# A change to a kernel

A Trainium2 kernel in raw Bass. Each change is traced through the code before it is run; then its result is given, and at the end why.

## The inputs

From the reference program:

~~~python
D_MODEL = 1024
BATCH = 1
SEQ = 512
DEPTH = 2
D_PLE = 256
D_MIX = D_MODEL
ATTN_WIDTH = D_MIX // 2
N_DIFF_HEADS = 4
DIFF_V_DIM = ATTN_WIDTH // N_DIFF_HEADS
DIFF_QK_DIM = DIFF_V_DIM // 2
CONV_WIDTH = D_MIX - ATTN_WIDTH
N_CONV_GROUPS = 8
CONV_GROUP_DIM = CONV_WIDTH // N_CONV_GROUPS
CONV_K = 3
D_IN = 3 * ATTN_WIDTH + 3 * CONV_WIDTH
D_FF = 2816
Q_BLOCK = 128
EPS = 1e-6
kernel_name = "hymba_diffattn_shortconv_macaron_ple"
_drawn_inputs = setup_inputs
def setup_inputs(seed: int = 0) -> dict:
    key = jax.random.key(seed)
    ks = iter(jax.random.split(key, 32))
    def nrm(shape, scale):
        return jax.random.normal(next(ks), shape, jnp.float32) * scale
    def gain(shape):
        return 1.0 + nrm(shape, 0.01)
    return {
        "x": nrm((BATCH, SEQ, D_MODEL), 1.0),
        "p": nrm((DEPTH, BATCH, SEQ, D_PLE), 1.0),
        "ffn1_norm": gain((DEPTH, D_MODEL)),
        "ffn1_w_gate": nrm((DEPTH, D_MODEL, D_FF), D_MODEL ** -0.5),
        "ffn1_w_up": nrm((DEPTH, D_MODEL, D_FF), D_MODEL ** -0.5),
        "ffn1_w_down": nrm((DEPTH, D_FF, D_MODEL), D_FF ** -0.5),
        "mix_norm": gain((DEPTH, D_MODEL)),
        "w_in": nrm((DEPTH, D_MODEL, D_IN), D_MODEL ** -0.5),
        "q_norm": gain((DEPTH, DIFF_QK_DIM)),
        "k_norm": gain((DEPTH, DIFF_QK_DIM)),
        "lambda_q1": nrm((DEPTH, DIFF_QK_DIM), 0.1),
        "lambda_k1": nrm((DEPTH, DIFF_QK_DIM), 0.1),
        "lambda_q2": nrm((DEPTH, DIFF_QK_DIM), 0.1),
        "lambda_k2": nrm((DEPTH, DIFF_QK_DIM), 0.1),
        "attn_out_norm": gain((DEPTH, DIFF_V_DIM)),
        "conv_w": nrm((DEPTH, CONV_K, CONV_WIDTH), CONV_K ** -0.5),
        "conv_b": nrm((DEPTH, CONV_WIDTH), 0.01),
        "conv_out_norm": gain((DEPTH, CONV_WIDTH)),
        "w_out": nrm((DEPTH, D_MIX, D_MODEL), D_MIX ** -0.5),
        "ffn2_norm": gain((DEPTH, D_MODEL)),
        "ffn2_w_gate": nrm((DEPTH, D_MODEL, D_FF), D_MODEL ** -0.5),
        "ffn2_w_up": nrm((DEPTH, D_MODEL, D_FF), D_MODEL ** -0.5),
        "ffn2_w_down": nrm((DEPTH, D_FF, D_MODEL), D_FF ** -0.5),
        "ple_norm": gain((DEPTH, D_MODEL)),
        "ple_w_gate": nrm((DEPTH, D_MODEL, D_MODEL), D_MODEL ** -0.5),
        "ple_w_proj": nrm((DEPTH, D_PLE, D_MODEL), D_PLE ** -0.5),
    }
def setup_inputs(seed=0):
    import zlib
    import numpy as np
    out = dict(_drawn_inputs(seed))
    spreads = {}
    factors = {'ffn1_norm': 7.353,
     'mix_norm': 3.337,
     'q_norm': 8.0,
     'k_norm': 8.0,
     'lambda_k1': 3.253,
     'attn_out_norm': 64.0,
     'conv_b': 57.368,
     'conv_out_norm': 62.807,
     'ffn2_norm': 8.0,
     'ple_norm': 64.0}
    for name, (base, spread) in spreads.items():
        noise = np.random.default_rng([zlib.crc32(name.encode()), seed]).standard_normal(out[name].shape)
        drawn = base * np.exp(spread * noise) if base else spread * noise
        out[name] = __import__('jax').numpy.asarray(drawn.astype(out[name].dtype))
    for name, factor in factors.items():
        out[name] = (out[name] * factor).astype(out[name].dtype)
    return out
~~~

## The kernel

This version passes the check below. Parts that the changes do not touch are left out, as marked.

~~~python
from contextlib import ExitStack
import math
import numpy as np
import concourse.bass as bass
from concourse import mybir
P = 128
T = 512
D = 1024
KD = D // P
D_FF = 2816
LAYERS = 2
D_PLE = 256
KP = D_PLE // P
HEADS = 4
QK = 64
EPS = 1e-6
PARTS = (12, 10)
assert sum(PARTS) * P == D_FF
PLE_BLOCKS = KD + KP
MIX = ([(k, 0) for k in "qkv"] + [(k, 1) for k in "qkv"] + [(k, 0) for k in "chb"]
       + [(k, 2) for k in "qkv"] + [(k, 1) for k in "chb"] + [(k, 3) for k in "qkv"]
       + [(k, 2) for k in "chb"] + [(k, 3) for k in "chb"])
COLUMN = {"q": 0, "k": 4, "v": 8, "b": 12, "c": 16, "h": 20}
FFN_CHUNKS = sum(2 * f + KD for f in PARTS)
AT_FFN = (0, FFN_CHUNKS + len(MIX) + KD)
AT_MIX = FFN_CHUNKS
AT_OUT = AT_MIX + len(MIX)
AT_PLE = AT_FFN[1] + FFN_CHUNKS
CHUNKS = AT_PLE + KD
RAW = 4
BLOCKS = max(PARTS)
G_FFN1, G_MIX, G_FFN2, G_PLE = (KD * s for s in range(4))
G_Q = 4 * KD
G_K = G_Q + 1
G_O = G_K + 1
G_CB = G_O + 1
G_CN = G_CB + 4
G_CW = G_CN + 4
GAINS = G_CW + 12
RESID = 4
NORMS = RESID + 4 * HEADS
def lambda_init(layer):
    return 0.8 - 0.6 * math.exp(-0.3 * layer)
def mix_hooks():
    places = []
    def put(chunk, block, task, head):
        places.append((chunk, block, len(places), task, head))
    for h in range(HEADS):
        b = MIX.index(("q", h))
        if h == 0:
            norms = ((2, 1), (2, 5), (2, 6), (3, 2))
        else:
            norms = ((1, 5), (2, 3), (2, 4), (3, 1))
        for (c, k), task in zip(norms, ("q_sum", "q_spread", "k_sum", "k_spread")):
            put(b + c, k, task, h)
        a = b + 3 + (h == 1)
        for i, (c, k) in enumerate([(0, 6), (1, 2), (2, 2), (3, 2)]):
            put(a + c, k, "score", (h, i))
            put(a + c + 1, 0, "weigh", (h, i))
            put(a + c + 1, 4, "turn", (h, i))
        put(a + 2, 3, "v_turn", h)
        put(a + 4, 7, "attend", h)
        put(a + 5, 3, "o_sum", h)
        put(a + 5, 7, "o_spread", h)
        c = MIX.index(("c", h))
        if c + 3 < len(MIX):
            put(c + 3, 7, "c_sum", h)
            put(c + 4, 4, "c_spread", h)
        else:
            put(c + 3, 4, "c_sum", h)
            put(c + 3, 6, "c_spread", h)
    hooks = {}
    for chunk, block, _, task, head in sorted(places):
        hooks.setdefault(chunk, []).append((block, task, head))
    return hooks
HOOKS = mix_hooks()
_ORDER = [(t[0], h) for c in sorted(HOOKS) for _, t, h in HOOKS[c] if t.endswith("_sum")]
_SPREADS = [(t[0], h) for c in sorted(HOOKS) for _, t, h in HOOKS[c] if t.endswith("_spread")]
assert _ORDER == _SPREADS and len(_ORDER) == 4 * HEADS
NORM_AT = {name: 2 + i for i, name in enumerate(_ORDER)}
RESID_AT = (0, 1, NORMS - 2, NORMS - 1)
Y_AT = {name: i for i, name in enumerate(n for n in _ORDER if n[0] in "oc")}
CONV_STEPS = 4
def build(nc, w_gu, w_down, w_mix, w_out, w_ple, x_in, p_in, vec_in, lam_in, out):
    f32, f32r = mybir.dt.float32, mybir.dt.float32r
    ALU, ACT, AX = mybir.AluOpType, mybir.ActivationFunctionType, mybir.AxisListType
    ctx = ExitStack()
    with ctx:
        def sb(name, cols, dt=f32):
            return ctx.enter_context(nc.sbuf_tensor(name, [P, cols], dt))
        def bank(name, banks=1):
            return ctx.enter_context(nc.psum_tensor(name, [P, banks * T], f32))
        def sem(name):
            return ctx.enter_context(nc.semaphore(name))
        x = sb("x", KD * T)
        h_hi, h_lo = sb("h_hi", KD * T, f32r), sb("h_lo", KD * T, f32r)
        a_hi, a_lo = sb("a_hi", BLOCKS * T, f32r), sb("a_lo", BLOCKS * T, f32r)
        raw = [sb(f"raw{s}", BLOCKS * P) for s in range(RAW)]
        w_hi = [sb(f"w_hi{s}", BLOCKS * P, f32r) for s in range(2)]
        w_lo = [sb(f"w_lo{s}", BLOCKS * P, f32r) for s in range(2)]
        p_hi, p_lo = sb("p_hi", KP * T, f32r), sb("p_lo", KP * T, f32r)
        rstd = sb("rstd", T)
        square_sum = sb("square_sum", T)
        square = sb("square", T)
        std, inv = sb("std", 8), sb("inv", 8)
        inv_wide = sb("inv_wide", T)
        tmp_a, tmp_b, tmp_c, tmp_d = (sb(f"tmp_{c}", T) for c in "abcd")
        q_t = [sb(f"q_t{s}", T) for s in range(2)]
        k_t = [sb(f"k_t{s}", T) for s in range(2)]
        v_t = sb("v_t", T)
        v_rows = [sb(f"v_rows{s}", T) for s in range(2)]
        exps = sb("exps", 2 * T)
        diff_at = [0, P, 3 * P, 6 * P]
        diff = sb("diff", 10 * P)
        diff_t = sb("diff_t", 4 * T)
        square_x = [square, diff_t[:, 0:T]]
        o_t = sb("o_t", T)
        u_pad = sb("u_pad", T + 2)
        row_top, row_max, row_sum, row_inv = (sb(f"row_{s}", 2) for s in ("top", "max", "sum", "inv"))
        ident, causal = sb("ident", P), sb("causal", P)
        ones2, halves = sb("ones2", 2), sb("halves", 2)
        eps = sb("eps", 1)
        vecs, gain = sb("vecs", LAYERS * GAINS), sb("gain", GAINS)
        lam_vecs = diff[:, 0:LAYERS * 4 * QK]
        lam_prod = o_t[:, 0:LAYERS * 2 * QK]
        lam_sum, lam_exp = sb("lam_sum", LAYERS * 2), sb("lam_exp", LAYERS * 2)
        neg_lam, neg_lam_now = sb("neg_lam", LAYERS), sb("neg_lam_now", 1)
        p_raw = exps
        acc = [bank(f"acc{s}") for s in range(2)]
# ... lines 130 to 155 left out
        conv_step, conv_done = sem("conv_step"), sem("conv_done")
        y_hi_done, y_lo_done = sem("y_hi_done"), sem("y_lo_done")
        p_hi_done, p_lo_done = sem("p_hi_done"), sem("p_lo_done")
        sigmoid_done, gated = sem("sigmoid_done"), sem("gated")
        def tile(t, k, n=1):
            return t[:, k * T:(k + n) * T]
        def dyn(t, k):
            return t[:, bass.ds(k * T, T)]
        def inner(l, f, part, t):
            return (2 * l + f) * sum(PARTS) + sum(PARTS[:part]) + t
        def ahead(turn, j):
            return (turn, j + 2) if j < 2 else (turn + 1, j - 2)
        block = ctx.enter_context(nc.Block())
        @block.sync
        def _(sp):
            def load(slot, src):
                sp.dma_start(raw[slot][:, 0:src.shape[-1]], src).then_inc(raw_loaded[slot], 16)
            def load_section(l, at, count, source):
                with sp.Fori(0, count // RAW) as i:
                    for j in range(RAW):
                        sp.wait_ge(lo_split, l * CHUNKS + at + RAW * i + j - RAW + 1)
                        load(j, source(RAW * i + j))
            sp.dma_start(vecs[:, :], vec_in).then_inc(consts_loaded, 16)
            sp.dma_start(lam_vecs[:, :], lam_in.partition_broadcast(P)).then_inc(consts_loaded, 16)
            for k in range(KD):
                sp.dma_start(tile(x, k), x_in[:, k * T:(k + 1) * T]).then_inc(x_loaded[k], 16)
            sp.sem_inc(p_loaded, 16)
            for semaphore in raw_loaded:
                sp.sem_inc(semaphore, 16 * CHUNKS // RAW)
            with sp.Fori(1, LAYERS + 1) as l:
                sp.wait_ge(p_lo_done, l)
                sp.wait_ge(diff_ready, l * 4 * HEADS)
                sp.dma_start(p_raw[:, :], p_in[l - 1, :, :]).then_inc(p_loaded, 16)
                for f in range(2):
# ... lines 190 to 196 left out
                    if f == 0:
                        load_section(l, AT_MIX, len(MIX), lambda n: w_mix[l - 1, n, :, :])
                        load_section(l, AT_OUT, KD, lambda n: w_out[l - 1, n, :, :])
                load_section(l, AT_PLE, KD, lambda n: w_ple[l - 1, n, :, :])
            for k in range(KD):
                sp.wait_ge(x_done, LAYERS * KD + k + 1)
                sp.dma_start(out[:, k * T:(k + 1) * T], tile(x, k)).then_inc(out_stored, 16)
            sp.wait_ge(out_stored, 16 * KD)
        @block.gpsimd
# ... lines 206 to 222 left out
        CONSTS = 7
        @block.tensor
        def _(pe):
            def passes(to, k, slot, right_hi, right_lo, start, stop):
                hi, lo = w_hi[slot][:, k * P:(k + 1) * P], w_lo[slot][:, k * P:(k + 1) * P]
                pe.matmul(to, hi, right_lo, start=start, stop=False)
                pe.matmul(to, hi, right_hi, start=False, stop=False)
                return pe.matmul(to, lo, right_hi, start=False, stop=stop)
            def group(l, turn, j, right, blocks, tile_ready=None, hooks=()):
# ... lines 232 to 235 left out
                for k in range(blocks):
                    if tile_ready:
                        tile_ready(k)
                    ins = passes(acc[j % 2][:, :], k, j % 2, tile(right[0], k), tile(right[1], k),
                                 k == 0, k == blocks - 1)
                    if k == blocks - 1:
# ... lines 242 to 244 left out
            def column_sums(nu, of, which, ready, count):
                pe.wait_ge(ready, count)
                pe.wait_ge(std_done, nu)
                for j in range(4):
                    ins = pe.matmul(sums[:, 2 * j:2 * j + 2], of[:, j * P:(j + 1) * P], which[:, :],
                                    start=True, stop=True)
                ins.then_inc(sums_done, 1)
            def spread_factors(nu):
                pe.wait_ge(wide_done, nu + 1)
                pe.wait_ge(norm_used, nu)
                for j in range(4):
                    ins = pe.transpose(spread[:, j * P:(j + 1) * P], inv_wide[:, j * P:(j + 1) * P], ident[:, :])
                ins.then_inc(spread_done, 1)
            def resid_hooks(l, s):
                nu = l * NORMS + RESID_AT[s]
                return ([(KD - 1,
                          lambda: column_sums(nu, square_sum, ones2, sq_x_added, (l * RESID + s + 1) * (KD - 1)))],
                        [(5, lambda: spread_factors(nu))])
            def h_ready(l, s):
                return lambda k: pe.wait_ge(h_lo_done, (l * RESID + s) * KD + k + 1)
            def section(l, turn, turns, right, blocks, ready=None, hooks=((), ())):
                if ready:
                    for j in range(4):
                        group(l, turn, j, right, blocks, tile_ready=ready if j == 0 else None,
                              hooks=hooks[j] if j < 2 else ())
                with pe.Fori(1 if ready else 0, turns) as i:
                    for j in range(4):
                        group(l, turn + i, j, right, blocks)
            def ffn(l, f):
                turn = AT_FFN[f] // 4
                for part, tiles in enumerate(PARTS):
                    if part == 0:
                        section(l, turn, tiles // 2, (h_hi, h_lo), KD, ready=h_ready(l, 2 * f),
                                hooks=resid_hooks(l, 2 * f))
                    else:
                        section(l, turn, tiles // 2, (h_hi, h_lo), KD)
                    turn += tiles // 2
                    section(l, turn, KD // 4, (a_hi, a_lo), tiles,
                            ready=lambda k: pe.wait_ge(a_lo_done, inner(l, f, part, k) + 1))
                    turn += KD // 4
            def mix_task(l, task, head):
                h, i = head if isinstance(head, tuple) else (head, 0)
                c = l * HEADS + h
                e = 4 * c + i
                s = h % 2
                if task.endswith("_sum"):
                    at = NORM_AT[task[0], h]
                    column_sums(l * NORMS + at, square, ones2 if task == "o_sum" else halves,
                                square_done, l * 4 * HEADS + at - 2 + 1)
                elif task.endswith("_spread"):
                    spread_factors(l * NORMS + NORM_AT[task[0], h])
                elif task == "v_turn":
                    pe.wait_ge(drained, l * CHUNKS + AT_MIX + MIX.index(("v", h)) + 1)
                    pe.wait_ge(o_ready, c)
                    for j in range(4):
                        ins = pe.transpose(values[:, j * P:(j + 1) * P], v_t[:, j * P:(j + 1) * P], ident[:, :])
                    ins.then_inc(v_turned, 1)
                elif task == "score":
                    pe.wait_ge(norm_used, l * NORMS + NORM_AT["k", h] + 1)
                    pe.wait_ge(exp_done, e)
                    n = P * (i + 1)
                    for m in range(2):
                        rows = slice(QK * m, QK * (m + 1))
                        ins = pe.matmul(scores[:, m * T:m * T + n], q_t[s][rows, i * P:(i + 1) * P],
                                        k_t[s][rows, 0:n], start=True, stop=True)
                    ins.then_inc(scores_done, 1)
                elif task == "turn":
                    pe.wait_ge(diff_ready, e + 1)
                    pe.wait_ge(diff_t_ready, e)
                    for j in range(i + 1):
                        at = diff_at[i] + j * P
                        ins = pe.transpose(turned[:, j * P:(j + 1) * P], diff[:, at:at + P], ident[:, :])
                    ins.then_inc(turn_done, 1)
                elif task == "attend":
                    pe.wait_ge(v_rows_ready, c + 1)
                    pe.wait_ge(diff_t_ready, 4 * c + 4)
                    for j in range(4):
                        ins = pe.matmul(values[:, j * P:T], v_rows[s][:, j * P:(j + 1) * P],
                                        diff_t[:, j * T + j * P:(j + 1) * T], start=j == 0, stop=j == 3)
                    ins.then_inc(attended, 1)
            def mixer_hooks(l, c):
                return [(k, lambda task=task, head=head: mix_task(l, task, head)) for k, task, head in HOOKS.get(c, [])]
            def mixer(l):
                resid = resid_hooks(l, 1)
                for c in range(len(MIX)):
                    group(l, (AT_MIX + c) // 4, c % 4, (h_hi, h_lo), KD,
                          tile_ready=h_ready(l, 1) if c == 0 else None,
                          hooks=resid[c] if c < 2 else mixer_hooks(l, c))
            def project(l):
                def y_ready(k):
                    pe.wait_ge(y_lo_done, l * 2 * HEADS + Y_AT[("o", k) if k < HEADS else ("c", k - HEADS)] + 1)
                section(l, AT_OUT // 4, KD // 4, (a_hi, a_lo), KD, ready=y_ready,
                        hooks=[mixer_hooks(l, len(MIX) + j) for j in range(2)])
            def embed(l):
                def both(turn, j, **how):
                    m = 4 * (turn - AT_PLE // 4) + j
                    pe.wait_ge(lo_split, l * CHUNKS + 4 * turn + j + 1)
                    pe.wait_ge(gated, l * KD + m - 1)
                    if isinstance(m, int) and m == 0:
                        pe.wait_ge(exp_done, (l + 1) * 4 * HEADS)
                        pe.wait_ge(p_lo_done, l + 1)
                    for k in range(KP):
                        passes(scores[:, (j % 2) * T:(j % 2 + 1) * T], KD + k, j % 2, tile(p_hi, k), tile(p_lo, k),
                               k == 0, k == KP - 1)
                    group(l, turn, j, (h_hi, h_lo), KD, **how)
                resid = resid_hooks(l, 3)
                for j in range(4):
                    both(AT_PLE // 4, j, tile_ready=h_ready(l, 3) if j == 0 else None, hooks=resid[j] if j < 2 else ())
                with pe.Fori(1, KD // 4) as i:
                    for j in range(4):
                        both(AT_PLE // 4 + i, j)
            pe.wait_ge(consts_ready, CONSTS)
            for semaphore, count in (
                (group_done, CHUNKS),
                (sums_done, NORMS),
                (spread_done, NORMS),
                (v_turned, HEADS),
                (scores_done, 4 * HEADS),
                (turn_done, 4 * HEADS),
                (attended, HEADS),
            ):
                pe.sem_inc(semaphore, count)
            with pe.Fori(1, LAYERS + 1) as l:
                ffn(l, 0)
                mixer(l)
                project(l)
                ffn(l, 1)
                embed(l)
        @block.scalar
        def _(act):
            def split(l, turn, j, blocks):
                w = blocks * P
                act.wait_ge(raw_loaded[j], 16 * (l * (CHUNKS // RAW) + turn + 1))
                act.activation(w_hi[j % 2][:, 0:w], raw[j][:, 0:w], ACT.Copy).then_inc(hi_split, 1)
            def result(l, turn, j):
                act.wait_ge(group_done, l * CHUNKS + 4 * turn + j + 1)
            def square_tile(l, s, k):
                if k == 0:
                    act.wait_ge(std_done, l * NORMS + RESID_AT[s])
                elif k > 2:
                    act.wait_ge(sq_x_added, (l * RESID + s) * (KD - 1) + k - 2)
                to = square_sum if k == 0 else square_x[k % 2]
                act.activation(to[:, :], tile(x, k), ACT.Square).then_inc(sq_x_done, 1)
            def hi_tile(k, gain_at):
                act.activation(tile(h_hi, k), tile(x, k), ACT.Copy,
                               scale=gain[:, gain_at + k:gain_at + k + 1]).then_inc(h_hi_done, 1)
            def norm_tile(l, s, k, gain_at):
                hi_tile(k, gain_at)
                square_tile(l, s, k)
            def take_std(nu, width):
                act.wait_ge(sums_done, nu + 1)
                act.wait_ge(inv_done, nu)
                act.activation(std[:, :], sums[:, 0:8], ACT.Sqrt, scale=1.0 / width,
                               bias=eps[:, 0:1]).then_inc(std_done, 1)
            def resid_norm(l, s):
                nu = l * NORMS + RESID_AT[s]
                take_std(nu, D)
                act.wait_ge(spread_done, nu + 1)
                act.activation(rstd[:, :], spread[:, :], ACT.Copy).then_inc(norm_used, 1)
            def ffn(l, f):
                turn = AT_FFN[f] // 4
                for part, tiles in enumerate(PARTS):
                    def two_tiles(i, blocks_next=KD, norm=False):
                        for half in range(2):
                            t = inner(l, f, part, 2 * i + half)
                            gate, up = 2 * half, 2 * half + 1
                            result(l, turn + i, gate)
                            split(l, *ahead(turn + i, gate), blocks_next if half else KD)
                            if norm and half == 0:
                                resid_norm(l, 2 * f)
                            act.wait_ge(drained, l * CHUNKS + 4 * (turn + i) + gate + 1)
                            act.wait_ge(inner_done, t)
                            act.activation(tmp_b[:, :], tmp_a[:, :], ACT.Silu).then_inc(silu_done, 1)
                            result(l, turn + i, up)
                            split(l, *ahead(turn + i, up), blocks_next if half else KD)
                            act.wait_ge(inner_done, t + 1)
                            act.activation(dyn(a_hi, 2 * i + half), tmp_d[:, :], ACT.Copy).then_inc(a_hi_done, 1)
                    if part == 0:
                        two_tiles(0, norm=True)
                    with act.Fori(1 if part == 0 else 0, tiles // 2 - 1) as i:
                        two_tiles(i)
                    two_tiles(tiles // 2 - 1, blocks_next=tiles)
                    turn += tiles // 2
                    after = KD if part == 0 or f == 0 else PLE_BLOCKS
                    for m in range(KD):
                        at, j = turn + m // 4, m % 4
                        result(l, at, j)
                        split(l, *ahead(at, j), tiles if m < KD - 2 else after)
                        if part == 1:
                            act.wait_ge(drained, l * CHUNKS + 4 * at + j + 1)
                            norm_tile(l, 2 * f + 1, m, G_MIX if f == 0 else G_PLE)
                    turn += KD // 4
            def take_square(l, kind, h, of):
                act.wait_ge(sums_done, l * NORMS + NORM_AT[kind, h])
                act.activation(square[:, :], of[:, :], ACT.Square).then_inc(square_done, 1)
            def mix_task(l, task, head):
                h, i = head if isinstance(head, tuple) else (head, 0)
                c = l * HEADS + h
                e = 4 * c + i
                s = h % 2
                if task.endswith("_sum"):
                    take_std(l * NORMS + NORM_AT[task[0], h], P if task == "o_sum" else QK)
                elif task in ("o_spread", "c_spread"):
                    act.wait_ge(norm_used, l * NORMS + NORM_AT[task[0], h] + 1)
                    act.activation(tile(a_hi, h + (HEADS if task == "c_spread" else 0)), tmp_d[:, :],
                                   ACT.Copy).then_inc(y_hi_done, 1)
                elif task == "v_turn":
                    act.wait_ge(v_turned, c + 1)
                    act.activation(v_rows[s][:, :], values[:, :], ACT.Copy).then_inc(v_rows_ready, 1)
                elif task == "score":
                    n = P * (i + 1)
                    act.wait_ge(max_ready, e + 1)
                    act.wait_ge(diff_ready, e)
                    if (h, i) == (0, 0):
                        act.wait_ge(p_lo_done, l + 1)
                    for m in range(2):
                        ins = act.activation(exps[:, m * T:m * T + n], scores[:, m * T:m * T + n], ACT.Exp,
                                             scale=QK ** -0.5, bias=row_max[:, m:m + 1],
                                             accum_out=row_sum[:, m:m + 1])
                    ins.then_inc(exp_done, 1)
                elif task == "turn":
                    act.wait_ge(turn_done, e + 1)
                    act.wait_ge(attended, c)
                    act.activation(diff_t[:, :].rearrange("p (j q) -> p j q", q=T)[:, 0:i + 1, i * P:(i + 1) * P],
                                   turned[:, 0:(i + 1) * P].rearrange("p (j q) -> p j q", q=P),
                                   ACT.Copy).then_inc(diff_t_ready, 1)
                elif task == "attend":
                    act.wait_ge(attended, c + 1)
                    if h:
                        act.wait_ge(norm_used, l * NORMS + NORM_AT["o", h - 1] + 1)
                    act.activation(o_t[:, :], values[:, :], ACT.Copy).then_inc(o_ready, 1)
                    act.wait_ge(o_ready, c + 1)
                    take_square(l, "o", h, o_t)
            def mixer(l):
                for c, (kind, h) in enumerate(MIX):
                    turn, j = (AT_MIX + c) // 4, c % 4
                    result(l, turn, j)
                    split(l, *ahead(turn, j), KD)
                    if c == 0:
                        resid_norm(l, 1)
                    if kind in "qk":
                        act.wait_ge(drained, l * CHUNKS + AT_MIX + c + 1)
                        take_square(l, kind, h, (q_t if kind == "q" else k_t)[h % 2])
                    if kind == "b":
                        act.wait_ge(conv_done, l * HEADS + h + 1)
                        take_square(l, "c", h, tmp_c)
                    for _, task, head in HOOKS.get(c + 1, []):
                        mix_task(l, task, head)
            def project(l):
                for m in range(KD):
                    turn, j = (AT_OUT + m) // 4, m % 4
                    result(l, turn, j)
                    split(l, *ahead(turn, j), KD)
                    for _, task, head in HOOKS.get(len(MIX) + m + 1, []):
                        mix_task(l, task, head)
                    act.wait_ge(drained, l * CHUNKS + AT_OUT + m + 1)
                    norm_tile(l, 2, m, G_FFN2)
            def embed(l):
                for m in range(KD):
                    turn, j = (AT_PLE + m) // 4, m % 4
                    result(l, turn, j)
                    if m < KD - 2:
                        split(l, *ahead(turn, j), PLE_BLOCKS)
                    if m == 0:
                        resid_norm(l, 3)
                    else:
                        next_square(l, m - 1)
                    act.wait_ge(drained, l * CHUNKS + AT_PLE + m + 1)
                    act.wait_ge(gated, l * KD + m)
                    act.activation(tmp_b[:, :], tmp_a[:, :], ACT.Sigmoid).then_inc(sigmoid_done, 1)
            def next_square(l, k):
                act.wait_ge(x_done, l * KD + k + 1)
                square_tile(l + 1, 0, k)
# ... lines 518 to 541 left out
            act.wait_ge(x_loaded[KD - 1], 16)
            with act.Fori(1, LAYERS + 1) as l:
                act.wait_ge(group_done, l * CHUNKS)
                split(l, 0, 0, KD)
# ... lines 546 to 559 left out
        def _(dve):
            def split(l, turn, j, blocks):
                w = blocks * P
                dve.wait_ge(hi_split, l * CHUNKS + 4 * turn + j + 1)
                dve.wait_ge(raw_loaded[j], 16 * (l * (CHUNKS // RAW) + turn + 1))
                dve.tensor_tensor(w_lo[j % 2][:, 0:w], raw[j][:, 0:w],
                                  w_hi[j % 2][:, 0:w].bitcast(f32), ALU.subtract).then_inc(lo_split, 1)
            def result(l, turn, j):
                dve.wait_ge(group_done, l * CHUNKS + 4 * turn + j + 1)
            def scaled(l, turn, j, to):
                dve.tensor_tensor(to, acc[j % 2][:, :], rstd[:, :], ALU.mult).then_inc(drained, 1)
                return l * CHUNKS + 4 * turn + j + 1
            def into_x(l, turn, j, m, factor):
                dve.scalar_tensor_tensor(out=tile(x, m), in0=acc[j % 2][:, :], scalar=factor, in1=tile(x, m),
                                         op0=ALU.mult, op1=ALU.add).then_inc(drained, 1)
            def add_squares(l, s, k):
                if k:
                    dve.wait_ge(sq_x_done, (l * RESID + s) * KD + k + 1)
                    if k > 1:
                        dve.wait_ge(sq_x_added, (l * RESID + s) * (KD - 1) + k - 1)
                    dve.tensor_tensor(square_sum[:, :], square_sum[:, :], square_x[k % 2][:, :],
                                      ALU.add).then_inc(sq_x_added, 1)
            def lo_tile(l, s, k, gain_at):
                dve.wait_ge(h_hi_done, (l * RESID + s) * KD + k + 1)
                dve.scalar_tensor_tensor(out=tile(h_lo, k), in0=tile(x, k),
                                         scalar=gain[:, gain_at + k:gain_at + k + 1],
                                         in1=tile(h_hi, k).bitcast(f32), op0=ALU.mult,
                                         op1=ALU.subtract).then_inc(h_lo_done, 1)
            def norm_tile(l, s, k, gain_at):
                lo_tile(l, s, k, gain_at)
                add_squares(l, s, k)
            def take_inv(nu):
                dve.wait_ge(std_done, nu + 1)
                dve.wait_ge(wide_done, nu)
                dve.reciprocal(inv[:, :], std[:, :]).then_inc(inv_done, 1)
                dve.wait_ge(inv_done, nu + 1)
                dve.wait_ge(spread_done, nu)
                dve.tensor_copy(inv_wide[:, :].rearrange("p (c d) -> p c d", d=QK),
                                inv[:, :].unsqueeze(2).broadcast_to([P, 8, QK])).then_inc(wide_done, 1)
            def resid_norm(l, s):
                take_inv(l * NORMS + RESID_AT[s])
                dve.wait_ge(norm_used, l * NORMS + RESID_AT[s] + 1)
            def ffn(l, f):
                turn = AT_FFN[f] // 4
                for part, tiles in enumerate(PARTS):
                    def two_tiles(i, blocks_next=KD, norm=False):
                        for half in range(2):
                            t = inner(l, f, part, 2 * i + half)
                            gate, up = 2 * half, 2 * half + 1
                            result(l, turn + i, gate)
                            split(l, *ahead(turn + i, gate), blocks_next if half else KD)
                            if norm and half == 0:
                                resid_norm(l, 2 * f)
                            dve.wait_ge(silu_done, t)
                            scaled(l, turn + i, gate, tmp_a[:, :])
                            result(l, turn + i, up)
                            split(l, *ahead(turn + i, up), blocks_next if half else KD)
                            count = scaled(l, turn + i, up, tmp_c[:, :])
                            dve.wait_ge(drained, count)
                            dve.wait_ge(silu_done, t + 1)
                            dve.wait_ge(a_hi_done, t)
                            dve.tensor_tensor(tmp_d[:, :], tmp_b[:, :], tmp_c[:, :], ALU.mult).then_inc(inner_done, 1)
                            dve.wait_ge(inner_done, t + 1)
                            dve.wait_ge(a_hi_done, t + 1)
                            dve.tensor_tensor(dyn(a_lo, 2 * i + half), tmp_d[:, :],
                                              dyn(a_hi, 2 * i + half).bitcast(f32), ALU.subtract).then_inc(a_lo_done, 1)
                    if part == 0:
                        two_tiles(0, norm=True)
                    with dve.Fori(1 if part == 0 else 0, tiles // 2 - 1) as i:
                        two_tiles(i)
                    two_tiles(tiles // 2 - 1, blocks_next=tiles)
                    turn += tiles // 2
                    after = KD if part == 0 or f == 0 else PLE_BLOCKS
                    for m in range(KD):
                        at, j = turn + m // 4, m % 4
                        result(l, at, j)
                        split(l, *ahead(at, j), tiles if m < KD - 2 else after)
                        into_x(l, at, j, m, 0.5)
                        if part == 1:
                            dve.wait_ge(drained, l * CHUNKS + 4 * at + j + 1)
                            norm_tile(l, 2 * f + 1, m, G_MIX if f == 0 else G_PLE)
                    turn += KD // 4
            def link(l, h, step, ins):
                ins.then_inc(conv_step, 1)
                dve.wait_ge(conv_step, (l * HEADS + h) * CONV_STEPS + step + 1)
            def convolve(l, h):
                taps = [gain[:, G_CW + 4 * t + h:G_CW + 4 * t + h + 1] for t in range(3)]
                link(l, h, 0, dve.tensor_tensor(u_pad[:, 2:T + 2], tmp_a[:, :], tmp_b[:, :], ALU.mult))
                link(l, h, 1, dve.tensor_scalar(tmp_c[:, :], u_pad[:, 2:T + 2], taps[2],
                                                gain[:, G_CB + h:G_CB + h + 1], ALU.mult, ALU.add))
                for t in (1, 0):
                    link(l, h, 3 - t, dve.scalar_tensor_tensor(out=tmp_c[:, :], in0=u_pad[:, t:T + t], scalar=taps[t],
                                                               in1=tmp_c[:, :], op0=ALU.mult, op1=ALU.add))
            def norm_out(l, kind, h, of, gain_at):
                y = l * 2 * HEADS + Y_AT[kind, h]
                k = h + (HEADS if kind == "c" else 0)
                nu = l * NORMS + NORM_AT[kind, h]
                dve.wait_ge(spread_done, nu + 1)
                dve.wait_ge(y_hi_done, y)
                if kind == "o":
                    dve.wait_ge(o_ready, l * HEADS + h + 1)
                else:
                    dve.wait_ge(conv_done, l * HEADS + h + 1)
                dve.scalar_tensor_tensor(out=tmp_d[:, :], in0=of[:, :], scalar=gain_at, in1=spread[:, :],
                                         op0=ALU.mult, op1=ALU.mult).then_inc(norm_used, 1)
                dve.wait_ge(norm_used, nu + 1)
                dve.wait_ge(y_hi_done, y + 1)
                dve.tensor_tensor(tile(a_lo, k), tmp_d[:, :], tile(a_hi, k).bitcast(f32),
                                  ALU.subtract).then_inc(y_lo_done, 1)
            def row_maxima(l, h, i):
                e = 4 * (l * HEADS + h) + i
                n = P * (i + 1)
                both = scores[:, :].rearrange("p (m k) -> p m k", m=2)
                dve.wait_ge(scores_done, e + 1)
                dve.wait_ge(exp_done, e)
                dve.tensor_tensor(both[:, :, i * P:n], both[:, :, i * P:n],
                                  causal[:, :].unsqueeze(1).broadcast_to([P, 2, P]), ALU.add).then_inc(masked, 1)
                dve.wait_ge(masked, e + 1)
                dve.tensor_reduce(row_top[:, :], both[:, :, 0:n], AX.X, ALU.max).then_inc(max_done, 1)
                dve.wait_ge(max_done, e + 1)
                dve.tensor_scalar(row_max[:, :], row_top[:, :], -(QK ** -0.5), None, ALU.mult).then_inc(max_ready, 1)
            def weigh(l, h, i):
                e = 4 * (l * HEADS + h) + i
                n = P * (i + 1)
                dve.wait_ge(exp_done, e + 1)
                dve.reciprocal(row_inv[:, :], row_sum[:, :]).then_inc(inv_step, 1)
                dve.wait_ge(inv_step, 2 * e + 1)
                dve.tensor_tensor(row_inv[:, 1:2], row_inv[:, 1:2], neg_lam_now[:, :], ALU.mult).then_inc(inv_step, 1)
                dve.wait_ge(inv_step, 2 * e + 2)
                dve.wait_ge(turn_done, e - 3)
                to = diff[:, diff_at[i]:diff_at[i] + n]
                dve.tensor_scalar(to, exps[:, 0:n], row_inv[:, 0:1], None, ALU.mult).then_inc(diff_step, 1)
                dve.wait_ge(diff_step, e + 1)
                dve.scalar_tensor_tensor(out=to, in0=exps[:, T:T + n], scalar=row_inv[:, 1:2], in1=to,
                                         op0=ALU.mult, op1=ALU.add).then_inc(diff_ready, 1)
            def mix_task(l, task, head):
                h, i = head if isinstance(head, tuple) else (head, 0)
                if task.endswith("_sum"):
                    take_inv(l * NORMS + NORM_AT[task[0], h])
                elif task in ("q_spread", "k_spread"):
                    of, g = (q_t[h % 2], G_Q) if task == "q_spread" else (k_t[h % 2], G_K)
                    dve.wait_ge(spread_done, l * NORMS + NORM_AT[task[0], h] + 1)
                    dve.scalar_tensor_tensor(out=of[:, :], in0=of[:, :], scalar=gain[:, g:g + 1],
                                             in1=spread[:, :], op0=ALU.mult, op1=ALU.mult).then_inc(norm_used, 1)
                elif task == "o_spread":
                    norm_out(l, "o", h, o_t, gain[:, G_O:G_O + 1])
                elif task == "c_spread":
                    norm_out(l, "c", h, tmp_c, gain[:, G_CN + h:G_CN + h + 1])
                elif task == "score":
                    row_maxima(l, h, i)
                elif task == "weigh":
                    weigh(l, h, i)
            def mixer(l):
                for c, (kind, h) in enumerate(MIX):
                    turn, j = (AT_MIX + c) // 4, c % 4
                    result(l, turn, j)
                    split(l, *ahead(turn, j), KD)
                    if c == 0:
                        resid_norm(l, 1)
                    if kind in "qk":
                        dve.wait_ge(scores_done, 4 * (l * HEADS + h - 1))
                    if kind == "v":
                        dve.wait_ge(v_turned, l * HEADS + h)
                    to = {"q": q_t[h % 2], "k": k_t[h % 2], "v": v_t, "c": tmp_a, "h": tmp_b, "b": tmp_b}[kind]
                    count = scaled(l, turn, j, to[:, :])
                    if kind == "h":
                        dve.wait_ge(drained, count)
                        convolve(l, h)
                    if kind == "b":
                        dve.wait_ge(drained, count)
                        dve.tensor_tensor(tmp_c[:, :], tmp_c[:, :], tmp_b[:, :], ALU.mult).then_inc(conv_done, 1)
                    for _, task, head in HOOKS.get(c + 1, []):
                        mix_task(l, task, head)
            def project(l):
                for m in range(KD):
                    turn, j = (AT_OUT + m) // 4, m % 4
                    result(l, turn, j)
                    split(l, *ahead(turn, j), KD)
                    for _, task, head in HOOKS.get(len(MIX) + m + 1, []):
                        mix_task(l, task, head)
                    into_x(l, turn, j, m, 1.0)
                    dve.wait_ge(drained, l * CHUNKS + AT_OUT + m + 1)
                    norm_tile(l, 2, m, G_FFN2)
            def embed(l):
                for m in range(KD):
                    turn, j = (AT_PLE + m) // 4, m % 4
                    result(l, turn, j)
                    if m < KD - 2:
                        split(l, *ahead(turn, j), PLE_BLOCKS)
                    if m == 0:
                        resid_norm(l, 3)
                    dve.wait_ge(sigmoid_done, l * KD + m)
                    scaled(l, turn, j, tmp_a[:, :])
                    dve.wait_ge(sigmoid_done, l * KD + m + 1)
                    dve.tensor_tensor(tmp_c[:, :], scores[:, (j % 2) * T:(j % 2 + 1) * T], tmp_b[:, :],
                                      ALU.mult).then_inc(gated, 1)
                    dve.wait_ge(gated, l * KD + m + 1)
                    dve.tensor_tensor(tile(x, m), tile(x, m), tmp_c[:, :], ALU.add).then_inc(x_done, 1)
                    if m:
                        add_squares(l + 1, 0, m - 1)
# ... lines 760 to 765 left out
            dve.wait_ge(lam_exp_ready, 1)
            for l in range(LAYERS):
                lam, g = neg_lam[:, l:l + 1], vecs[:, l * GAINS + G_O:l * GAINS + G_O + 1]
                dve.tensor_tensor(lam, lam_exp[:, 2 * l + 1:2 * l + 2], lam_exp[:, 2 * l:2 * l + 1],
# ... lines 770 to 772 left out
                dve.tensor_scalar(g, g, 1.0 - lambda_init(l), None, ALU.mult).then_inc(gain_scaled, 1)
            dve.wait_ge(setup_step, 2 + 2 * LAYERS)
            dve.wait_ge(gain_scaled, LAYERS)
            dve.wait_ge(consts_ready, CONSTS)
            for semaphore, count in (
# ... lines 778 to 792 left out
                (diff_ready, 4 * HEADS),
                (conv_step, HEADS * CONV_STEPS),
                (conv_done, HEADS),
                (y_lo_done, 2 * HEADS),
                (p_lo_done, 1),
                (gated, KD),
                (gain_ready, 2),
            ):
                dve.sem_inc(semaphore, count)
            for k in range(KD - 1):
                dve.wait_ge(x_loaded[k], 16)
                add_squares(1, 0, k)
            dve.wait_ge(x_loaded[KD - 1], 16)
            with dve.Fori(1, LAYERS + 1) as l:
                dve.wait_ge(h_hi_done, l * RESID * KD)
                dve.tensor_copy(gain[:, :], vecs[:, bass.ds((l - 1) * GAINS, GAINS)]).then_inc(gain_ready, 1)
                dve.tensor_copy(neg_lam_now[:, :], neg_lam[:, bass.ds(l - 1, 1)]).then_inc(gain_ready, 1)
                dve.wait_ge(gain_ready, 2 * l + 2)
                dve.wait_ge(x_done, l * KD)
                dve.wait_ge(group_done, l * CHUNKS)
                split(l, 0, 0, KD)
                for k in range(KD):
                    lo_tile(l, 0, k, G_FFN1)
                    if k == KD // 2:
                        add_squares(l, 0, KD - 1)
                split(l, 0, 1, KD)
                dve.wait_ge(p_hi_done, l + 1)
                dve.tensor_tensor(p_lo[:, :], p_raw[:, :], p_hi[:, :].bitcast(f32), ALU.subtract).then_inc(p_lo_done, 1)
                ffn(l, 0)
                mixer(l)
                project(l)
                ffn(l, 1)
                embed(l)
def blocked(w, tiles_in):
    lead = w.shape[:-2]
    w = w.reshape(*lead, tiles_in, P, w.shape[-1] // P, P)
    n = len(lead)
    w = w.transpose(*range(n), n + 2, n + 1, n, n + 3)
    return np.ascontiguousarray(w.reshape(*lead, w.shape[n], P, tiles_in * P))
def columns(v):
    return v.reshape(LAYERS, -1, P).transpose(0, 2, 1)
def kernel(**inputs):
    import concourse.bacc as bacc
    from concourse.bass_utils import run_bass_kernel_spmd as run
    a = {name: np.asarray(v) for name, v in inputs.items()}
    arrays = {}
    gate_up = []
    for f in ("ffn1", "ffn2"):
        g, u = (blocked(a[f"{f}_w_{s}"], KD) for s in ("gate", "up"))
        gate_up.append(np.stack([g, u], axis=2).reshape(LAYERS, -1, P, KD * P))
    arrays["w_gu"] = np.stack(gate_up, axis=1)
    row = 0
    for part, tiles in enumerate(PARTS):
        arrays[f"w_down{part}"] = np.stack(
            [blocked(a[f"{f}_w_down"][:, row:row + tiles * P], tiles) for f in ("ffn1", "ffn2")], axis=1)
        row += tiles * P
    w_in = blocked(a["w_in"], KD)
    arrays["w_mix"] = np.stack([w_in[:, COLUMN[kind] + h] for kind, h in MIX], axis=1)
    arrays["w_out"] = blocked(a["w_out"], KD)
    arrays["w_ple"] = np.concatenate([blocked(a["ple_w_gate"], KD), blocked(a["ple_w_proj"], KP)], axis=-1)
    arrays["x_in"] = a["x"].reshape(T, KD, P).transpose(2, 1, 0).reshape(P, KD * T)
    arrays["p_in"] = a["p"].reshape(LAYERS, T, KP, P).transpose(0, 3, 2, 1).reshape(LAYERS, P, KP * T)
    vec = [columns(a[n]) for n in ("ffn1_norm", "mix_norm", "ffn2_norm", "ple_norm")]
    vec += [columns(np.tile(a[n], (1, 2))) for n in ("q_norm", "k_norm")]
    vec += [columns(a[n]) for n in ("attn_out_norm", "conv_b", "conv_out_norm")]
    vec.append(columns(a["conv_w"]))
    vec = np.concatenate(vec, axis=2)
    arrays["vec_in"] = vec.transpose(1, 0, 2).reshape(P, LAYERS * GAINS)
    arrays["lam_in"] = np.stack([a[f"lambda_{s}"] for s in ("q1", "k1", "q2", "k2")], axis=1).reshape(-1)
    arrays = {name: np.ascontiguousarray(v) for name, v in arrays.items()}
    nc = bacc.Bacc("TRN2", target_bir_lowering=False, num_devices=1)
    dram = {name: nc.dram_tensor(name, v.shape, mybir.dt.from_np(v.dtype), kind="ExternalInput").ap()
            for name, v in arrays.items()}
    out = nc.dram_tensor("out", (P, KD * T), mybir.dt.float32, kind="ExternalOutput").ap()
    downs = [dram.pop(f"w_down{part}") for part in range(len(PARTS))]
    build(nc, w_down=downs, out=out, **dram)
    got = run(nc, [arrays], core_ids=[0]).results[0]["out"]
    return np.ascontiguousarray(got.reshape(P, KD, T).transpose(2, 1, 0)).reshape(1, T, D)
~~~

## The check

Each version is built for the chip and then run in the instruction-level simulator with its race detector on. The run must end, and the outputs must be finite and agree with the reference within bounds. A version can fail by a data race, a semaphore race, a deadlock, NaN or inf, wrong values, a read of memory that it has not written, or a refusal by the build. The simulator fills memory that was never written with NaN and refuses most reads of bytes that still belong to an earlier tile.

## Change 1, to the kernel above

~~~diff
--- before.py
+++ after.py
@@ -57,11 +57,11 @@
         for i, (c, k) in enumerate([(0, 6), (1, 2), (2, 2), (3, 2)]):
             put(a + c, k, "score", (h, i))
             put(a + c + 1, 0, "weigh", (h, i))
-            put(a + c + 1, 4, "turn", (h, i))
+            put(a + c + 2, 1, "turn", (h, i))
         put(a + 2, 3, "v_turn", h)
-        put(a + 4, 7, "attend", h)
-        put(a + 5, 3, "o_sum", h)
-        put(a + 5, 7, "o_spread", h)
+        put(a + 5, 3, "attend", h)
+        put(a + 5, 7, "o_sum", h)
+        put(a + 6, 4, "o_spread", h)
         c = MIX.index(("c", h))
         if c + 3 < len(MIX):
             put(c + 3, 7, "c_sum", h)
~~~

### Trace

1. The diff, hunk by hunk (one hunk, in `mix_hooks`).
   - `turn` moves from `(a+c+1, 4)` to `(a+c+2, 1)`: `diff`, `turned`, `diff_t`, `turn_done`, `diff_t_ready`.
   - `attend` moves from `(a+4, 7)` to `(a+5, 3)`: `values`, `o_t`, `square`, `attended`, `o_ready`.
   - `o_sum` moves from `(a+5, 3)` to `(a+5, 7)`: `sums`, `std`, `inv`, `inv_wide`.
   - `o_spread` moves from `(a+5, 7)` to `(a+6, 4)`: `spread`, `tmp_d`, `a_hi`, `a_lo`, `y_lo_done`.

2. Positions. MIX is q0 k0 v0, q1 k1 v1, c0 h0 b0, q2 k2 v2, c1 h1 b1, q3 k3 v3, c2 h2 b2, c3 h3 b3 (24 chunks). So b = 0, 3, 9, 15 and a = 3, 7, 12, 18. New `turn` chunks are 5-8, 9-12, 14-17, 20-23. `attend` is at (8,3), (12,3), (17,3), (23,3). `o_sum` is at block 7 of 8, 12, 17, 23. `o_spread` is at block 4 of 9, 13, 18, 24.

3. Do the asserts hold? Sums: q0 k0 q1 k1 o0 c0 q2 k2 o1 c1 q3 k3(17,4) o2(17,7) c2(21,7) o3(23,7) c3(24,4). Spreads: q3(17,3), k3(18,1), o2(18,4), c2(22,4), o3(24,4), c3(24,6). At (24,4), o3's spread has the lower index and sorts before c3's sum. The lists match, with 16 entries. `NORM_AT` now puts k3 before o2; `Y_AT` stays o0 c0 o1 c1 o2 c2 o3 c3, so o3 is 6.

4. Can a later `weigh` overwrite `diff` before its delayed turn? Head 1's first weigh is at (8,0), before head 0's last turn at (8,1). It writes `diff_at[0]`; the last turn reads from `diff_at[3]`. The same slot is covered by `dve.wait_ge(turn_done, e - 3)`. Closed.

5. Does `diff_t` survive until `attend`? Head 1's turn 0 is at (9,1), head 0's attend at (8,3), and ACT holds the copy by `act.wait_ge(attended, c)`. `pe.wait_ge(diff_t_ready, e)` protects `turned`. `values` is protected by `pe.wait_ge(o_ready, c)` at v_turn and `v_rows_ready` at attend.

6. Does the k3/o2 swap stall chunk 17? ACT at c=16 squares k3, then runs attend for o2, whose `take_square` waits `sums_done` past k3. PE issues k3's sums at (17,4) with that square ready. DVE's o2 `take_inv` waits for k3's spread at (18,1). Chunk 18's split and chunk 16's drain precede DVE's hooks at c=16, so those printed dependencies allow PE to get there. k3's spread needs q3's `norm_used`, issued earlier on DVE. No cycle appears.

7. Are hooks of chunk 24 serviced? ACT and DVE take `HOOKS.get(24)` at c=23 in `mixer`; PE takes `mixer_hooks(l, len(MIX) + j)` with j=0 in `project`. All three do.

8. Does PE reach hook (24,4)? `project` passes `ready=y_ready` to j=0, and `group` calls `tile_ready(k)` before block k's `passes`. For k=3 the wait is `y_lo_done >= l*8 + Y_AT["o",3] + 1`; with l=1 that is 8+6+1 = 15.
   - k=0 needs 9, k=1 needs 11, k=2 needs 13: o0, o1 and o2 supply these.
   - After the initial 8, o0 c0 o1 c1 o2 c2 bring the semaphore to 14.
   - The fifteenth count comes from `norm_out(l, "o", 3, ...)`, which first executes `dve.wait_ge(spread_done, nu + 1)`.
   - That increment is made by `spread_factors` for o3, now a block 4 hook of this same chunk.
   - PE is parked at block 3, ahead of that hook in its own program.

9. Can anything else supply the count? c3's `y_lo_done` is later on DVE, behind the same wait, and also needs PE hooks (24,4) and (24,6). ACT waits in o3's spread task for `norm_used`, which DVE has not issued. Before the change, o3's spread was at (23,7), so block 3 found its data; c3's spread at block 6 precedes `y_ready(7)`. The hook call inside `group` is partly left out, but the printed lines leave no place between block 3's wait and its matmuls, and a block 4 hook belongs to a later block.

10. Remaining place: `square_x[1]` lies in `diff_t`, rewritten by `norm_tile` in `project`. Attend of head 3 at (23,3) has finished before ACT's `attended` wait and following copy, so that reuse is ordered.

11. Forecast: the moves up to chunk 23 are covered by their waits. In the first layer's chunk 24, PE waits for 15 with the semaphore at 14, DVE waits for PE's spread, and ACT waits for DVE. The cycle does not depend on timing. A hang is expected, with no earlier race found.

Verdict before the run: it deadlocks (chance of passing: 3 in 100).

### Result

The version deadlocked.

~~~text
DeadlockException: Deadlock detected!
simulate(): machine quiescent with 12 timeline(s) still parked — deadlock:
  Core 0: DVE waits for PE, PE waits for DVE.
  The program has branches, so an instruction said to be still to come may never run.
  Core 0: DVE is stuck at I-8147 (EventSemaphore, just before kernel.py:663): spread_done (Sem135) is 36 and must be >= 37. PE I-945 (Matmult, kernel.py:256) adds 1 on each pass of its loop, and PE is stuck in that loop at I-3143; 19 more instructions would add to it.
  Core 0: PE is stuck at I-3143 (Matmult, kernel.py:228): y_lo_done (Sem158) is 14 and must be >= 15. DVE I-7599 (TensorTensor, kernel.py:667) adds 1 on each pass of its loop, and DVE is stuck in that loop at I-8147; 7 more instructions would add to it.
  Core 0: PL is stuck at I-9097 (EventSemaphore, just after kernel.py:221): barrier_Pool_Activation_PE_DVE_SP_gather (Sem96) is 0 and must be >= 4. SP I-9094 (Drain, just after kernel.py:203) would add 1, but comes 92 instructions after I-9129, where SP is stuck; 3 more instructions would add to it.
  Core 0: ACT is stuck at I-5852 (Activation, ker
~~~

## Trying a fix

Steps 8 and 9 found it: PE at I-3143 needs `y_lo_done` 15 and sees 14; DVE at I-8147 needs `spread_done` 37 and sees 36. Head 3's `o_spread` at (24, 4) sits behind `y_ready(3)`. Block 2 keeps the delay and precedes that wait.

~~~diff
--- before.py
+++ after.py
@@ -62,5 +62,5 @@
         put(a + 5, 3, "attend", h)
         put(a + 5, 7, "o_sum", h)
-        put(a + 6, 4, "o_spread", h)
+        put(a + 6, 2 if h == HEADS - 1 else 4, "o_spread", h)
         c = MIX.index(("c", h))
         if c + 3 < len(MIX):
~~~

At (24, 2) the spread follows at most the waits for 9, 11 and 13, which o0, o1 and o2 supply. DVE and ACT can then produce count 15 before block 3 needs it. Both norm orders stay equal, and heads 0 to 2 keep their places. c3's hooks at blocks 4 and 6 still precede `y_ready(7)`. The remaining risk is a fault past chunk 24 that the hang hid; the printed waits show none. Chance of passing: 94 in 100.

The patched version passed the check.

The run confirms that the cycle is gone and that no second fault showed behind it; the patched version was not run on a chip. The patch cures the fault: PE issues head 3's spread before it waits at block 3. It adds no wait. It gives up two blocks of the delay for head 3 alone, while every other move of the change stays. Block 0 or 1 of chunk 24 would also precede that wait.

## Why change 1 failed

The rule comes from the code: a PE instruction cannot supply a count that an earlier PE wait needs. Before the change, head 3's spread was a hook of the last `mixer` chunk, so PE issued it before any `y_ready` wait of `project`.

A chip would hang too, since the waits are in the program; the Trainium skill's page on debugging hangs lists unsatisfiable semaphore waits as a cause. Not run on a chip.

The trace in hindsight. The forecast was right. Step 8 decided it, with step 9 closing the other suppliers; both hold.

Both steps, and the fix, rested on the partly left-out `group` for where hooks are called. The failing run settles that doubt as far as this case needs: PE is stuck at a Matmult on `y_lo_done`, with the `spread_done` increment still to come. It also bears out step 6, since the run got past chunk 17 in the first layer. The trace named no second fault, and the patched version passed without one.

To carry over. When a hook on an in-order queue is moved later into a chunk whose blocks wait on per-tile counts, find the block that consumes the hook's eventual result and check that its wait comes after the hook, using completion-order counts rather than tile order.
